# Two modulated layers: retention, attention and recurrence mixing, feed-forward blocks, final norm

A Trainium2 kernel in Tile, and a series of changes to it. Each change is traced through the code, then its result is given.

The kernel runs 256 tokens of stream `X` and 256 of stream `CTX` through modulated layers with model width 1024. Projections run on the TensorEngine as three matmuls each (`mm3`, `rows_mm3`) over operands split into a high and a low `F32R` part. The splits, norms and element-wise work are spread over the Vector, Scalar and GPSIMD engines. Modulation vectors come from `ada_first` for the first norm and from the `ada_v` generators, which `ada_some` advances between other work; `ada_finish` adds the bias and indicator rows and multiplies by the gain rows that `layout` prepared, transposes the result into `vec` and stores gate rows in `grow`. Buffers are slots shared by tag (`big`, `mid`, `sml`, the PSUM banks `ps`, `nr`, `at`), data dependencies are tracked automatically, and `in_order` fixes the instruction order on chosen engines.

## The inputs

The reference program's inputs, by name, type and shape:

~~~text
x: float32 [1, 256, 1024]
c: float32 [1, 1024]
ctx: float32 [1, 256, 1024]
c_ctx: float32 [1024]
ada_w: float32 [2, 1024, 6144]
ada_b: float32 [2, 6144]
norm_g: float32 [2, 4, 1024]
ret_w_in: float32 [1, 1024, 8192]
ret_w_out: float32 [1, 2048, 1024]
ret_decay_f: float32 [1, 4]
ret_decay_b: float32 [1, 4]
diff_w_in: float32 [1, 1024, 3072]
diff_w_out: float32 [1, 1024, 1024]
diff_lq1: float32 [1, 64]
diff_lk1: float32 [1, 64]
diff_lq2: float32 [1, 64]
diff_lk2: float32 [1, 64]
diff_subln: float32 [1, 128]
ffn_w_up: float32 [2, 1024, 5632]
ffn_conv_w: float32 [2, 3, 2816]
ffn_conv_b: float32 [2, 2816]
ffn_w_down: float32 [2, 2816, 1024]
rel_bias_2: float32 [32, 16]
norm_mix_g_2: float32 [1, 1024]
w_in_2: float32 [1, 1024, 7752]
conv_w_2: float32 [1, 4, 512]
conv_b_2: float32 [1, 512]
w_r_2: float32 [1, 8, 64, 64]
b_r_2: float32 [1, 512]
w_i_2: float32 [1, 8, 64, 64]
b_i_2: float32 [1, 512]
lru_lambda_2: float32 [1, 512]
w_pa_2: float32 [1, 512, 1024]
w_pb_2: float32 [1, 512, 1024]
w_pc_2: float32 [1, 512, 1024]
w_o_2: float32 [1, 1024, 1024]
norm_mlp_g_2: float32 [1, 1024]
w_up_2: float32 [1, 1024, 4096]
w_down_2: float32 [1, 4096, 1024]
final_norm_g_2: float32 [1024]
~~~

## The kernel

This version passes the check below. Parts that the changes do not touch are left out, as marked.

~~~python
import math
from contextlib import ExitStack, contextmanager
import numpy as np
import concourse.bass as bass
import concourse.tile as tile
from concourse import mybir
from concourse._compat import with_exitstack
F32 = mybir.dt.float32
F32R = mybir.dt.float32r
F16 = mybir.dt.float16
BF16 = mybir.dt.bfloat16
AF = mybir.ActivationFunctionType
ALU = mybir.AluOpType
AX = mybir.AxisListType
P = 128
D = 1024
KC = 8
NH = 4
EPS = 1e-6
NPAIR = 22
LAM_INIT = 0.8 - 0.6 * math.exp(-0.3)
NEG = -1e30
N_COPY = 23
CTX, X = 0, 1
DEBUG = {}
@with_exitstack
def block_kernel(ctx: ExitStack, tc: tile.TileContext, A, out):
    nc = tc.nc
    V, S, G, T = nc.vector, nc.scalar, nc.gpsimd, nc.tensor
    cst = ctx.enter_context(tc.tile_pool(name="cst", bufs=1))
    sp = ctx.enter_context(tc.tile_pool(name="sp", bufs=2))
    psp = ctx.enter_context(tc.tile_pool(name="psp", bufs=2, space=bass.MemoryType.PSUM))
    dp = ctx.enter_context(tc.tile_pool(name="dp", bufs=1, space=bass.MemoryType.DRAM))
    n_name = [0]
    def nm(base):
        n_name[0] += 1
        return f"{base}_{n_name[0]}"
    def big(shape, dt=F32):
        return sp.tile(shape, dt, tag="big", bufs=14, name=nm("big"))
    def mid(shape, dt=F32):
        return sp.tile(shape, dt, tag="mid", bufs=4, name=nm("mid"))
    def sml(shape, dt=F32):
        n = 1
        for d in shape[1:]:
            n *= d
        if n <= 256:
            return sp.tile(shape, dt, tag="s1", bufs=5, name=nm("s1"))
        return sp.tile(shape, dt, tag="sml", bufs=4, name=nm("sml"))
    def tiny(shape, dt=F32):
        return sp.tile(shape, dt, tag="tiny", bufs=8, name=nm("tiny"))
    def junk():
        return sp.tile([P, 512], BF16, tag="junk", bufs=1, name=nm("junk"))
    def bank():
        return psp.tile([P, 512], F32, tag="ps", bufs=2, name=nm("ps"))
    def nbank():
        return psp.tile([P, 512], F32, tag="nr", bufs=2, name=nm("nr"))
    def abank():
        return psp.tile([P, 512], F32, tag="at", bufs=4, name=nm("at"))
    def const(name, shape, dt=F32, make=None):
        t = cst.tile(shape, dt, name=name) if make is None else make(shape, dt)
        nc.sync.dma_start(t, A[name])
        return t
    def ph_a(shape, dt=F32):
        return sp.tile(shape, dt, tag="ph_a", bufs=1, name=nm("ph_a"))
    def ph_b(shape, dt=F32):
        return sp.tile(shape, dt, tag="ph_b", bufs=1, name=nm("ph_b"))
    def dump(key, ap):
        if key in DEBUG:
            nc.sync.dma_start(DEBUG[key], ap)
    def f32(ap):
        return ap.bitcast(F32)
    @contextmanager
    def in_order(*engines):
        traced = nc.cur_bb.bb.instructions
        last = traced[-1] if len(traced) else None
        yield
        start = 0 if last is None else next(k for k in reversed(range(len(traced))) if traced[k] is last) + 1
        only = [e.engine for e in engines]
        prev = {i.engine: i.name for i in traced[:start]}
        for i in traced[start:]:
            if only and i.engine not in only:
                continue
            if i.engine in prev:
                tc.add_manual_dep(i, prev[i.engine], mybir.DependencyInfo(
                    mybir.DependencyClass.NoSync, mybir.DependencyReason.DATA), reason="in_order")
            prev[i.engine] = i.name
    def load_w(src):
        st = sp.tile([P, 2048], F32, tag="st", bufs=2, name=nm("st"))
        nc.sync.dma_start(st, src)
        return st
    HELD, ROWS, ROWS_256 = 64, 0, 192
    def split_w(st, half, wide=0, at=HELD):
        if wide % 2:
            hl = big([P, 2, 1024], F32R)
        else:
            hl = sp.tile([P, 2048 + 64], F32R, tag="hl", bufs=5, name=nm("hl"))
            hl = hl[:, at // 4:at // 4 + 2048].rearrange("p (a c) -> p a c", a=2)
        src = st[:, 1024 * half:1024 * half + 1024]
        S.activation(hl[:, 0, :], src, AF.Copy)
        (G if wide // 2 else V).tensor_tensor(hl[:, 1, :], src, f32(hl[:, 0, :]), op=ALU.subtract)
        return hl
    def wchunks(src, wide=(0, 0), at=HELD):
        st = load_w(src)
        return [split_w(st, i, wide[i], at) for i in range(2)]
    def mm3(o, lh, ll, rh, rl, start, stop):
        T.matmul(o, lh, rh, start=start, stop=False)
        T.matmul(o, lh, rl, start=False, stop=False)
        T.matmul(o, ll, rh, start=False, stop=stop)
    cc = const("cc", [P, 54])
    ident = const("ident", [P, P])
    nhalf = cst.tile([P, 16], F32, name="nhalf")
    V.memset(nhalf, -0.5)
    def power(v, width=1):
        r = tiny([P, width])
        G.tensor_tensor(r, v, nhalf[:, 0:width], op=ALU.pow)
        return r
    def rms2(halves, n):
        ss = tiny([P, 2])
        for i in range(2):
            S.activation(junk()[:, 0:halves[i].shape[-1]], halves[i], AF.Square, scale=n ** -0.5,
                         accum_out=ss[:, i:i + 1])
        v = tiny([P, 1])
        V.tensor_scalar(v, ss[:, 0:1], ss[:, 1:2], EPS, op0=ALU.add, op1=ALU.add)
        return power(v)
    cs = cst.tile([P, 8, 2], F32, name="cs")
    S.activation(cs.rearrange("p k s -> p s k"), cc[:, 0:16].rearrange("p (s k) -> p s k", s=2), AF.Silu)
    cs32 = mid([P, 8, 32])
    V.memset(cs32, 0.0)
    V.tensor_copy(cs32[:, :, 0:2], cs)
    sel = cst.tile([P, 2, 32], F32, name="sel")
    V.memset(sel, 0.0)
    for i in range(2):
        V.memset(sel[:, i, i:i + 1], 1.0)
    vec = {}
    grow = dp.tile([2, 2, 2, D], F32, name="grow")
    def ada_finish(l, g, pa, r0):
        bg = mid([P, 2, 512])
        nc.sync.dma_start(bg, A["ada_bg"][l * 3 + g])
        gb = bg[:, 0, :]
        V.scalar_tensor_tensor(gb[r0:P], pa[r0:P], a_ind[r0:P, g:g + 1], gb[r0:P], op0=ALU.add, op1=ALU.add)
        V.tensor_tensor(gb, gb, bg[:, 1, :], op=ALU.mult)
        pt = nbank()
        for q in range(4):
            T.transpose(pt[:, 128 * q:128 * q + 128], gb[:, 128 * q:128 * q + 128], ident)
        vt = cst.tile([P, 2, 2, 2, 4], F32, name=f"vec{l}{g}")
        for s in range(2):
            V.tensor_copy(vt[:, s], pt.rearrange("p (q s j r) -> p s r j q", q=4, s=2, j=2, r=32)[:, s, 0:2])
        vec[l, g] = vt.rearrange("p s v j q -> p s (v j q)")
        if g > 0:
            for s in range(2):
                for j in range(2):
                    r = 32 * (2 * s + j) + g - 1
                    nc.sync.dma_start(grow[l, g - 1, s:s + 1, 512 * j:512 * j + 512], gb[r:r + 1, :])
    def ada_v(l, g):
        streams = (CTX, X) if l == 0 or g == 0 else (X,)
        pa = nbank()
        for half in range(2):
            acc = big([P, 2, 1024])
            for k in range(KC):
                t = mid([P, 1024])
                nc.sync.dma_start(t, A["ada_w"][(l * 3 + g - 1) * 8 + k][:, 1024 * half:1024 * half + 1024])
                for s in streams:
                    if k == 0:
                        V.tensor_scalar(acc[:, s, :], t, cs[:, k, s:s + 1], None, op0=ALU.mult)
                    else:
                        V.scalar_tensor_tensor(acc[:, s, :], t, cs[:, k, s:s + 1], acc[:, s, :],
                                               op0=ALU.mult, op1=ALU.add)
                yield
            for s in streams:
                for j in range(2):
                    r = 32 * (2 * s + j)
                    T.matmul(pa[r:r + 32, :], sel[:, half, :], acc[:, s, 512 * j:512 * j + 512],
                             start=(half == 0), stop=(half == 1))
            if half == 0:
                yield
        ada_finish(l, g, pa, 64 * streams[0])
        yield
    def gate_row(l, g, s):
        t = mid([P, D])
        a = grow[l, g - 1, s, :]
        nc.sync.dma_start(t, bass.AP(tensor=a.tensor, offset=a.offset, ap=[[0, P], [1, D]]))
        return t
    lgt = cc[:, 42:54]
    def softplus_neg(n_cols):
        z = cst.tile([P, n_cols], F32, name="sp_z")
        e = cst.tile([P, n_cols], F32, name="sp_e")
        d = cst.tile([P, n_cols], F32, name="sp_d")
        q = cst.tile([P, n_cols], F32, name="sp_q")
        V.tensor_scalar(z, lgt, -1.0, None, op0=ALU.mult)
        V.tensor_tensor(d, lgt, z, op=ALU.max)
        S.activation(e, d, AF.Exp, scale=-1.0)
        V.tensor_scalar(d, e, 2.0, None, op0=ALU.add)
        V.reciprocal(d, d)
        V.tensor_tensor(e, e, d, op=ALU.mult)
        V.tensor_tensor(d, e, e, op=ALU.mult)
        V.tensor_scalar(q, d, 1.0 / 17.0, 1.0 / 15.0, op0=ALU.mult, op1=ALU.add)
        for c in (13.0, 11.0, 9.0, 7.0, 5.0, 3.0, 1.0):
            V.tensor_tensor(q, q, d, op=ALU.mult)
            V.tensor_scalar(q, q, 1.0 / c, None, op0=ALU.add)
        V.tensor_tensor(q, q, e, op=ALU.mult)
        V.tensor_scalar(z, z, 0.0, None, op0=ALU.max)
        V.scalar_tensor_tensor(q, q, 2.0, z, op0=ALU.mult, op1=ALU.add)
        return q
    def load_first(half, b):
        st = big([P, KC, 256])
        nc.sync.dma_start(st, A["ada_first"][4 * half + b])
        return st
    first = [cst.tile([P, 2, KC], F32, name=f"first{half}") for half in range(2)]
    v_shift, v_scale = first
    def ada_first(half, b, w):
        pa = nbank()
        for k in range(KC):
            j = k % 4
            T.matmul(pa[32 * j:32 * j + 32, 0:256], cs32[:, k, :], w[:, k, :], start=(k < 4), stop=(k >= 4))
        sb = sml([P, 256])
        S.activation(sb, pa[:, 0:256], AF.Copy)
        yield
        pt = nbank()
        for m in range(2):
            T.matmul(pt[:, 2 * m:2 * m + 2], sb[:, 128 * m:128 * m + 128], cc[:, 40:42], start=True, stop=True)
        vt = first[half][:, :, 2 * b:2 * b + 2]
        o = 16 + 8 * half + 2 * b
        V.tensor_tensor(vt, pt[:, 0:4].rearrange("p (m s) -> p s m", m=2),
                        cc[:, o:o + 2].unsqueeze(1).to_broadcast([P, 2, 2]), op=ALU.add)
        if half == 1:
            V.scalar_tensor_tensor(vt, vt, 1.0, cc[:, 32 + 2 * b:34 + 2 * b].unsqueeze(1).to_broadcast([P, 2, 2]),
                                   op0=ALU.add, op1=ALU.mult)
        yield
    h = [None, None]
    def norm_tb(hs, tb, emit, bank_of=nbank, on_act=(False, True)):
        r = rms2([hs[:, tb, 0:512], hs[:, tb, 512:1024]], D)
        xn = [sml([P, 4, 128]) for _ in range(2)]
        for half in range(2):
            xf = xn[half].rearrange("p q t -> p (q t)")
            src = hs[:, tb, 512 * half:512 * half + 512]
            if on_act[half]:
                S.activation(xf, src, AF.Copy, scale=r)
            else:
                V.tensor_scalar(xf, src, r, None, op0=ALU.mult)
        def turn():
            for half in range(2):
                pt = bank_of()
                for q in range(4):
                    T.transpose(pt[:, 128 * q:128 * q + 128], xn[half][:, q, :], ident)
                emit(tb, half, pt, xn[half])
        return turn
    def scale_shift(o, i, k, scale_of, shift_of, on_act):
        if shift_of is None:
            if on_act:
                S.activation(o, i, AF.Copy, scale=scale_of(k))
            else:
                V.tensor_scalar(o, i, scale_of(k), None, op0=ALU.mult)
        elif on_act:
            S.activation(o, i, AF.Identity, bias=shift_of(k), scale=scale_of(k))
        else:
            V.tensor_scalar(o, i, scale_of(k), shift_of(k), op0=ALU.mult, op1=ALU.add)
    def norm_to_T(hs, scale_of, shift_of):
        uh = big([P, KC, 256], F32R)
        ul = big([P, KC, 256], F32R)
        def emit(tb, half, pt, u):
            for q in range(4):
                scale_shift(u[:, q, :], pt[:, 128 * q:128 * q + 128], 4 * half + q, scale_of, shift_of, q % 2 == 1)
            oh = uh[:, 4 * half:4 * half + 4, 128 * tb:128 * tb + 128]
            ol = ul[:, 4 * half:4 * half + 4, 128 * tb:128 * tb + 128]
            S.activation(oh, u, AF.Copy)
            V.tensor_tensor(ol, u, f32(oh), op=ALU.subtract)
        return lambda tb: norm_tb(hs, tb, emit), (uh, ul)
    def mod_T(l, which, s):
        if which == 0:
            v = vec[l, 0]
            return norm_to_T(h[s], lambda k: v[:, s, 8 + k:9 + k], lambda k: v[:, s, k:k + 1])
        v1, v2 = vec[l, 1], vec[l, 2]
        return norm_to_T(h[s], lambda k: v2[:, s, k:k + 1], lambda k: v1[:, s, 8 + k:9 + k])
    def residual(hs, tb, banks, grow_t):
        t = [sml([P, 512]) for _ in range(2)]
        r = rms2(banks, D)
        for n in range(2):
            V.tensor_tensor(t[n], banks[n], grow_t[:, 512 * n:512 * n + 512], op=ALU.mult)
        for n in range(2):
            sl = hs[:, tb, 512 * n:512 * n + 512]
            V.scalar_tensor_tensor(sl, t[n], r, sl, op0=ALU.mult, op1=ALU.add)
    SKEW, SK_LAST = 3, 3
# ... lines 283 to 285 left out
    AFTER = 0
    N_FIRST, FLUSH_UP, FLUSH_V = 3, 0, 0
    W_UP = (0, 0, 1, 1, 1, 2)
    W7, W13 = (1, 0, 3, 1), (0, 1, 1, 0)
    W_V = (0, 1, 1, 0)
    RET_BANKS = ((abank, bank), (abank, abank))
    UP_BANKS = ((3, 5), (5, 7))
    NEW_FIRST = (1, 0)
    OPENING = """
# ... lines 295 to 300 left out
    def rows_out(*args):
        for _ in rows_gen(*args):
            pass
    def rows_gen(srcs, nk, lhs, done, skew=0, n_big=0):
        acc = [[abank(), abank()] for _ in range(2)]
        def step(k, tb, hl, n):
            ah, al = lhs(k, tb)
            rows_mm3(acc[tb][n], ah, al, hl[:, 0, 512 * n:512 * n + 512],
                     hl[:, 1, 512 * n:512 * n + 512], k == 0, k == nk - 1)
        late = []
        wide = lambda k: nk - skew <= k < nk - skew + n_big
        for i, src in enumerate(srcs):
            for j, hl in enumerate(wchunks(src, (wide(2 * i), wide(2 * i + 1)), ROWS)):
                k = 2 * i + j
                for n in range(2):
# ... lines 316 to 321 left out
                yield
        after = done(0, acc[0])
        for n in range(2):
            for i, (k, hl) in enumerate(late):
                step(k, 1, hl, n)
                if n == 1 and i == AFTER and after:
# ... lines 328 to 332 left out
        if after:
            after()
        after = done(1, acc[1])
        if after:
            after()
    def rows_mm3(o, xh, xl, wh, wl, start, stop):
        T.matmul(o, xh, wh, start=start, stop=False)
        T.matmul(o, xh, wl, start=False, stop=False)
        T.matmul(o, xl, wh, start=False, stop=stop)
    pending = []
    def flush(n=100):
        while pending and n:
            pending.pop(0)()
            n -= 1
    def later(f):
        return lambda tb: pending.append(lambda: f(tb)())
    def first_now(f):
        def g(tb):
            turn = f(tb)
            if tb == 0:
                return turn
            pending.append(turn)
        return g
    def form_b(u, tb, ch, po):
        uh, ul = u
        for k in range(KC):
            cch, o = ch[k // 4], 256 * (k % 4)
            rows_mm3(po, uh[:, k, 128 * tb:128 * tb + 128], ul[:, k, 128 * tb:128 * tb + 128],
                     cch[:, 0, o:o + 256], cch[:, 1, o:o + 256], k == 0, k == KC - 1)
    def halves_first(u, srcs, evac, ahead):
        chs = [wchunks(src, W_UP[2 * i:2 * i + 2], ROWS_256) for i, src in enumerate(srcs)]
        for tb in range(2):
            for i, ch in enumerate(chs):
                pb = bank()
                form_b(u, tb, ch, pb[:, 0:256])
# ... lines 368 to 374 left out
    def behind(n, end):
        order = []
        for j in range(n):
            order += [n + j, j]
        return order + list(range(2 * n, end))
    def ffn(l, s, uT, nxt, skew, n_big=0):
        uh, ul = uT
        hid = []
        n_first = N_FIRST if l == 1 else 0
        if n_first:
            rows = big([P, n_first, 2, 256])
            ahead = halves_first(uT, [A["ffn_up"][l * NPAIR + j] for j in range(n_first)],
                                 lambda j, tb, pb: S.activation(rows[:, j, tb, :], pb, AF.Copy),
                                 A["ffn_up"][l * NPAIR + n_first])
        for j in behind(n_first, NPAIR):
            while j // 4 >= len(hid):
                hid.append(big([P, min(4, NPAIR - 4 * len(hid)), 2, 256], F32R))
            hd = hid[j // 4][:, j % 4]
            cw = fcw[l][:, j, :]
# ... lines 394 to 403 left out
            for part in (1, 0):
                for k in range(KC if j >= n_first else 0):
                    cch = (c0, c1)[k // 4]
                    o = 256 * (k % 4) + 128 * part
                    mm3(pv[:, 256 * part:256 * part + 256], cch[:, 0, o:o + 128], cch[:, 1, o:o + 128],
                        uh[:, k, :], ul[:, k, :], k == 0, k == KC - 1)
            t = sml([P, 256])
            V.tensor_scalar(t, pv[:, 256:512], cw[:, 1:2], cw[:, 3:4], op0=ALU.mult, op1=ALU.add)
            V.scalar_tensor_tensor(t[:, 1:256], pv[:, 256:511], cw[:, 0:1], t[:, 1:256], op0=ALU.mult, op1=ALU.add)
            V.scalar_tensor_tensor(t[:, 0:255], pv[:, 257:512], cw[:, 2:3], t[:, 0:255], op0=ALU.mult, op1=ALU.add)
            S.activation(t, t, AF.Silu)
            V.tensor_tensor(t, t, pv[:, 0:256], op=ALU.mult)
            S.activation(hd[:, 0, :], t, AF.Copy)
            V.tensor_tensor(hd[:, 1, :], t, f32(hd[:, 0, :]), op=ALU.subtract)
        g_t = gate_row(l, 2, s)
        def done(tb, banks):
            residual(h[s], tb, banks, g_t)
            return nxt(tb)
        rows_out([A["ffn_down"][l * 11 + i] for i in range(11)], NPAIR,
                 lambda k, tb: (hid[k // 4][:, k % 4, 0, 128 * tb:128 * tb + 128],
                                hid[k // 4][:, k % 4, 1, 128 * tb:128 * tb + 128]), done, skew, n_big)
    raw = [big([P, KC, 256]), big([P, KC, 256])]
    def raw_norm(s, tb):
        def emit(tb, half, pt, u):
            o = raw[s][:, 4 * half:4 * half + 4, 128 * tb:128 * tb + 128]
            ptv = pt.rearrange("p (q t) -> p q t", q=4)
            if half == 0:
                V.tensor_copy(o, ptv)
            else:
                S.activation(o, ptv, AF.Copy)
        return norm_tb(h[s], tb, emit, bank, (False, False))
    def mod_first(s, k, shift, u):
        uh, ul = u
        t = sml([P, 2, 256])
        for i in range(2):
            scale_shift(t[:, i, :], raw[s][:, k + i, :], k + i, lambda k: v_scale[:, s, k:k + 1],
                        (lambda k: v_shift[:, s, k:k + 1]) if shift else None, i == 1)
        S.activation(uh[:, k:k + 2], t, AF.Copy)
        V.tensor_tensor(ul[:, k:k + 2], t, f32(uh[:, k:k + 2]), op=ALU.subtract)
    def pair():
        return big([P, KC, 256], F32R), big([P, KC, 256], F32R)
    def qk_mm(pb, ch, m):
        for s in range(2):
            uh, ul = U[s]
            for k in range(KC):
                cch = ch[k // 4]
                o = 256 * (k % 4) + 128 * m
                mm3(pb[:, 256 * s:256 * s + 256], cch[:, 0, o:o + 128], cch[:, 1, o:o + 128],
                    uh[:, k, :], ul[:, k, :], k == 0, k == KC - 1)
    def shift_bias(ch):
        pa = nbank()
        for k in range(KC):
            j, o = k % 4, 256 * (k % 4)
            for part in range(2):
                T.matmul(pa[32 * j:32 * j + 32, 0:256], sh32[:, k, :], f32(ch[k // 4][:, part, o:o + 256]),
                         start=(k < 4 and part == 0), stop=(k >= 4 and part == 1))
        sb = sml([P, 256])
        S.activation(sb, pa[:, 0:256], AF.Copy)
        yield
        pt = nbank()
        for m in range(2):
            T.matmul(pt[:, 2 * m:2 * m + 2], sb[:, 128 * m:128 * m + 128], cc[:, 40:42], start=True, stop=True)
        b = tiny([P, 4])
        V.tensor_copy(b, pt[:, 0:4])
        yield b
    pairs_done = {}
    def qk_k(op, pb, ch, s, u, k0):
        uh, ul = u
        n = pairs_done[op] = pairs_done.get(op, 0) + 1
        for k in (k0, k0 + 1):
            for m in range(2):
                cch = ch[k // 4]
                o = 256 * (k % 4) + 128 * m
                mm3(pb[m][:, 256 * s:256 * s + 256], cch[:, 0, o:o + 128], cch[:, 1, o:o + 128],
                    uh[:, k, :], ul[:, k, :], n == 1 and k == k0, n == KC and k > k0)
    UA, U = [None, None], [None, None]
    opening = in_order()
# ... lines 481 to 489 left out
    def step(name):
        op, arg = name[0], name[1:]
        if op == "L":
# ... lines 493 to 497 left out
            else:
                n = "qkvw".index(arg[0])
                if arg[0] not in st_o:
                    st_o[arg[0]] = sp.tile([P, 2048], F32, tag="st", bufs=2, name=nm("st"))
# ... lines 502 to 513 left out
        elif op == "S":
            n = "v" if arg[0] == "w" else arg[0]
            ch_o[n].append(split_w(st_o[arg[0]], int(arg[1]), W_V[len(ch_o[n])] if n == "v" else 0, ROWS if n == "v" else HELD))
        elif op in "mu":
            s = "cx".index(arg[0])
# ... lines 519 to 525 left out
        elif op == "h":
            G.memset(sh32, 0.0)
            V.tensor_copy(sh32[:, :, 0:2], v_shift.rearrange("p s k -> p k s"))
        elif op == "b":
            ada[arg] = shift_bias(ch_o[arg])
# ... lines 531 to 541 left out
    lg = cst.tile([P, 8], F32, name="lg")
    V.tensor_scalar(lg, spl[:, 0:8], -1.0, None, op0=ALU.mult)
    a_ind = const("ada_ind", [P, 3])
    dump("u_ctx", f32(U[CTX][0]))
    fcw = [cst.tile([P, NPAIR, 4], F32, name=f"fcw{l}") for l in range(2)]
# ... lines 547 to 551 left out
    yscr = dp.tile([4, NH - 1, P, 512], F32, name="yscr")
    more_ada = [ada_v(l, g) for (l, g) in ((0, 1), (0, 2), (1, 0), (1, 1), (1, 2))]
    def ada_some(n):
        for _ in range(n):
            while more_ada:
                try:
                    next(more_ada[0])
                    break
                except StopIteration:
                    more_ada.pop(0)
    PSEG = {0: {0: [(0, 0, 0, 512)], 1: [(512, 128, 0, 384)], 2: [(896, 256, 0, 256)], 3: [(1152, 384, 0, 128)]},
            1: {0: [(0, 0, 384, 128), (128, 256, 128, 256)], 1: [(384, 0, 256, 256), (640, 256, 0, 256)],
                2: [(896, 256, 384, 128)], 3: [(1024, 256, 256, 256)]}}
    def pcol(d, jb, qb):
        for (c, p0, m0, w) in PSEG[d][jb]:
            if p0 <= 128 * qb < p0 + w:
                return c + 128 * qb - p0
        return None
    ada_late = 0
    ada_rate = ((1, 1, 1), (2, 1, 2), (1, 2, 1), (2, 3, 2))
    for hd in range(NH):
        base = hd * 8
        qk = big([P, 2, 2, 512])
        for which in range(2):
# ... lines 576 to 582 left out
            for m in range(2):
                if b is None:
                    qk_mm(pb[m], ch, m)
                    S.activation(dst[:, m, 0:256], pb[m][:, 0:256], AF.Copy)
                else:
                    S.activation(dst[:, m, 0:256], pb[m][:, 0:256], AF.Identity, bias=b[:, 2 * m:2 * m + 1])
                for i, tab in ((m, rtab[:, m]), (m + 2, rtab[:, 1 - m])):
# ... lines 590 to 592 left out
                    else:
                        V.scalar_tensor_tensor(t[i], pb[m][:, 256:512], b[:, 2 * m + 1:2 * m + 2], tab,
                                               op0=ALU.add, op1=ALU.mult)
            G.tensor_tensor(dst[:, 0, 256:512], t[0], t[1], op=ALU.subtract)
            G.tensor_tensor(dst[:, 1, 256:512], t[2], t[3], op=ALU.add)
        if hd == 0:
# ... lines 599 to 607 left out
        def rows512(i0, evac, ch=None):
            ch = ch or wchunks(A["ret_in"][base + i0], at=ROWS) + wchunks(A["ret_in"][base + i0 + 1], at=ROWS)
            for tb4 in range(4):
                uh, ul = U[tb4 // 2]
                cs_ = slice(128 * (tb4 % 2), 128 * (tb4 % 2) + 128)
                pb = bank()
                for k in range(KC):
                    o = 512 * (k % 2)
                    rows_mm3(pb, uh[:, k, cs_], ul[:, k, cs_], ch[k // 2][:, 0, o:o + 512],
                             ch[k // 2][:, 1, o:o + 512], k == 0, k == KC - 1)
                evac(tb4, pb)
                ada_some(ada_rate[hd][i0 // 2 - 1])
        def evac_v(tb4, pb):
            S.activation(vh[:, tb4, :], pb, AF.Copy)
            V.tensor_tensor(vl[:, tb4, :], pb, f32(vh[:, tb4, :]), op=ALU.subtract)
# ... lines 623 to 626 left out
        def pslice(d, c, w, part):
            if c < 896:
                return pp[d][:, part, c:c + w]
            o = 384 * d + c - 896
            return pp[2][:, part, o:o + w]
# ... lines 632 to 667 left out
    with in_order():
# ... lines 669 to 674 left out
        bscr = dp.tile([16, N_COPY, 383], F32, name="bscr")
        nc.sync.dma_start(bscr, btab[:, 0:383].unsqueeze(1).to_broadcast([16, N_COPY, 383]))
    yT_r = {}
    def y_feat(s, tb, hd, src):
        yh, yl = yT_r[s]
        pt = nbank()
        for q in range(4):
            T.transpose(pt[:, 128 * q:128 * q + 128], src[:, 128 * q:128 * q + 128], ident)
        ptv = pt.rearrange("p (q t) -> p q t", q=4)
        k0 = 4 * (hd % 2)
        oh = yh[hd // 2][:, k0:k0 + 4, 128 * tb:128 * tb + 128]
        ol = yl[hd // 2][:, k0:k0 + 4, 128 * tb:128 * tb + 128]
        S.activation(oh, ptv, AF.Copy)
        V.tensor_tensor(ol, ptv, f32(oh), op=ALU.subtract)
# ... lines 689 to 705 left out
        def done(tb, banks):
            residual(h[s], tb, banks, g_t)
            return nxt[0](tb)
        def mk():
            f, u = mod_T(0, 1, s)
            nxt[0] = f if s == CTX else later(f)
            nxt[1] = u
# ... lines 713 to 751 left out
    def heads_T(t, dst, pos):
        pt = nbank()
        for q in range(4):
            T.transpose(pt[:, 128 * q:128 * q + 128], t[:, 128 * q:128 * q + 128], ident)
        S.activation(dst[:, :, pos:pos + 128], pt.rearrange("p (q t) -> p q t", q=4), AF.Copy)
    def evac_k_ctx(g):
        def f(tb, pb):
            t = sml([P, 512])
            S.activation(t, pb, AF.Copy)
            pending.append(lambda: heads_T(t, kT[g], 256 + 128 * tb))
        return f
# ... lines 763 to 779 left out
    def ctx_k(g):
        return proj512(4 + 2 * g, uc, evac_k_ctx(g))
    def ctx_v(g):
        return proj512(8 + 2 * g, uc, lambda tb, pb: S.activation(vv[g][:, 2 + tb, :], pb, AF.Copy))
    with in_order():
# ... lines 785 to 788 left out
        lsum = cst.tile([P, 2], F32, name="lsum")
        V.tensor_reduce(lsum, lpr, axis=AX.X, op=ALU.add)
        lexp = cst.tile([P, 2], F32, name="lexp")
        S.activation(lexp, lsum, AF.Exp)
        nlam = cst.tile([P, 1], F32, name="nlam")
# ... lines 794 to 798 left out
    def x_k(g):
        return proj512(4 + 2 * g, ux, evac_rope(kT[g], slice(0, 4)))
    def x_v(g):
        return proj512(8 + 2 * g, ux, lambda tb, pb: S.activation(vv[g][:, tb, :], pb, AF.Copy))
    def x_q(g):
        return proj512(0 + 2 * g, ux, evac_rope(qT, slice(4 * g, 4 * g + 4)))
# ... lines 805 to 845 left out
    def pipeline(units, new=0):
        live = []
        units = list(units)
        while units or live:
            if units:
                live.append(units.pop(0))
            for u in (live[-1:] + live[:-1] if new else list(live)):
                try:
                    next(u)
                except StopIteration:
                    live.remove(u)
            yield
    def weave(*gens):
        gens = [list(g) for g in gens]
        while gens:
            for g in list(gens):
                for _ in range(g[1]):
                    try:
                        next(g[0])
                    except StopIteration:
                        gens.remove(g)
                        break
    def run(gen):
        for _ in gen:
            pass
    def chain(*gens):
        for g in gens:
            yield from g
# ... lines 874 to 880 left out
    def done(tb, banks):
        residual(h[X], tb, banks, g_t)
        return first_now(nf)(tb)
# ... lines 884 to 899 left out
    def projT(i, evac):
        c0, c1 = wchunks(A["mix_in"][i])
        pb = bank()
        for m in range(2):
            for k in range(KC):
                cch = (c0, c1)[k // 4]
                o = 256 * (k % 4) + 128 * m
                mm3(pb[:, 256 * m:256 * m + 256], cch[:, 0, o:o + 128], cch[:, 1, o:o + 128],
                    uh[:, k, :], ul[:, k, :], k == 0, k == KC - 1)
        evac(pb)
    def projT512(i, dst):
        for j in range(2):
            projT(i + j, lambda pb: S.activation(dst[:, 2 * j:2 * j + 2, :].rearrange("p a t -> p (a t)"), pb, AF.Copy))
            yield
    def projR512(ch, dst):
        for tb in range(2):
            cs_ = slice(128 * tb, 128 * tb + 128)
            pb = bank()
            for k in range(KC):
                o = 512 * (k % 2)
                rows_mm3(pb, uh[:, k, cs_], ul[:, k, cs_], ch[k // 2][:, 0, o:o + 512],
                         ch[k // 2][:, 1, o:o + 512], k == 0, k == KC - 1)
            S.activation(dst[:, tb, :], pb, AF.Copy)
            yield
# ... lines 924 to 941 left out
    wi = cst.tile([P, 2, 8], F32, name="wi")
# ... lines 943 to 989 left out
    def top_keys():
        for it in range(8):
            for qb in range(2):
                m8 = tiny([P, 8])
                V.max(m8, scores[qb])
                V.match_replace(scores[qb], m8, scores[qb], -3e38)
                yield
        for qb in range(2):
            V.tensor_scalar(pen[qb], scores[qb], -2e38, NEG, op0=ALU.is_gt, op1=ALU.mult)
        yield
    yT = {}
    qk2 = {}
    def qk_proj(br, q_i, k_i):
        qk2[br] = big([P, 2, 4, 256])
        yield from projT512(q_i, qk2[br][:, 0])
        yield from projT512(k_i, qk2[br][:, 1])
# ... lines 1006 to 1058 left out
    def attention(br):
        yT[br] = big([P, 2, 4, 256], F32R)
        yield from pipeline((attn_unit(br, h2, e, qb) for h2 in range(2) for e in range(2) for qb in range(2)), NEW_FIRST[br])
    flat = lambda t: t.rearrange("p a t -> p (a t)")
    gates = []
    def recurrence():
        with in_order():
            lruc = const("lruc", [P, 4, 8])
            gw = const("gw", [P, 2, 4, 128], F32, mid)
            hb = cst.tile([P, 2, 4], F32, name="hb")
            V.tensor_scalar(hb, lruc[:, :, 5:7].rearrange("p b c -> p c b"), 0.5, None, op0=ALU.mult)
            nsp = cst.tile([P, 4], F32, name="nsp")
# ... lines 1071 to 1106 left out
        def halves():
            with in_order():
                S.activation(yT[2][:, 0], xcv, AF.Copy)
                V.tensor_tensor(yT[2][:, 1], xcv, f32(yT[2][:, 0]), op=ALU.subtract)
        pending.append(halves)
    def gate_proj():
        gates.append(big([P, 8, 256]))
        for i in range(12):
            gd = gates[2 - i // 4][:, 2 * (i % 4):2 * (i % 4) + 2, :]
            projT(19 + i, lambda pb: S.activation(gd.rearrange("p a t -> p (a t)"), pb, AF.Tanh, scale=0.5))
            if i == 5:
                flush()
            yield
# ... lines 1120 to 1125 left out
    def next_p():
        if not pend:
            pend.extend(wchunks(A["mix_p"][nxt_p[0]]))
            nxt_p[0] += 1
        return pend.pop(0)
    for mp in range(4):
# ... lines 1132 to 1148 left out
        for q in range(2):
            t = ts_[q][0]
            G.tensor_tensor(t, t, ts_[q][2], op=ALU.add)
            md = mT[mp // 2][:, (2 * mp + q) % 4]
            S.activation(md[:, 0, :], t, AF.Copy, scale=0.5)
            V.scalar_tensor_tensor(md[:, 1, :], t, 0.5, f32(md[:, 0, :]), op0=ALU.mult, op1=ALU.subtract)
    nf, (uh, ul) = norm_to_T(h[X], lambda k: g2[:, 1, k:k + 1], None)
    def done(tb, banks):
        for n in range(2):
            sl = h[X][:, tb, 512 * n:512 * n + 512]
            V.tensor_tensor(sl, sl, banks[n], op=ALU.add)
        return first_now(nf)(tb)
    rows_out([A["mix_o"][i] for i in range(4)], 8,
             lambda k, tb: (mT[k // 4][:, k % 4, 0, 128 * tb:128 * tb + 128],
                            mT[k // 4][:, k % 4, 1, 128 * tb:128 * tb + 128]), done, SK3, NB3)
    dump("h_tm", h[X])
    hid = []
    rows = big([P, N_FIRST, 2, 256])
    def evac_rows(i, tb, pb):
        S.activation(rows[:, i, tb, :], pb, AF.Relu)
        V.tensor_tensor(rows[:, i, tb, :], rows[:, i, tb, :], rows[:, i, tb, :], op=ALU.mult)
    ahead = halves_first((uh, ul), [A["mlp_up"][i] for i in range(N_FIRST)], evac_rows, A["mlp_up"][N_FIRST])
    for i in behind(N_FIRST, 16):
        while i // 2 >= len(hid):
            hid.append(big([P, 4, 2, 256], F32R))
        if i < N_FIRST:
# ... lines 1175 to 1179 left out
            for e in range(2):
                hd = hid[(2 * i + e) // 4][:, (2 * i + e) % 4]
                S.activation(hd[:, 0, :], pb[:, 256 * e:256 * e + 256], AF.Copy)
                V.tensor_tensor(hd[:, 1, :], pb[:, 256 * e:256 * e + 256], f32(hd[:, 0, :]), op=ALU.subtract)
            continue
        def evac(pb):
            t = sml([P, 512])
            S.activation(t, pb, AF.Relu)
            t2 = sml([P, 2, 256])
            V.tensor_tensor(t2.rearrange("p a t -> p (a t)"), t, t, op=ALU.mult)
            for e in range(2):
                c = 2 * i + e
                hd = hid[c // 4][:, c % 4]
                S.activation(hd[:, 0, :], t2[:, e, :], AF.Copy)
                V.tensor_tensor(hd[:, 1, :], t2[:, e, :], f32(hd[:, 0, :]), op=ALU.subtract)
        c0, c1 = ahead if i == N_FIRST else wchunks(A["mlp_up"][i])
        pb = bank()
        for m in range(2):
            for k in range(KC):
                cch = (c0, c1)[k // 4]
                o = 256 * (k % 4) + 128 * m
                mm3(pb[:, 256 * m:256 * m + 256], cch[:, 0, o:o + 128], cch[:, 1, o:o + 128],
                    uh[:, k, :], ul[:, k, :], k == 0, k == KC - 1)
        evac(pb)
    fg = mid([P, D])
    nc.sync.dma_start(fg, A["fgain"])
    def done(tb, banks):
# ... lines 1207 to 1209 left out
        o = [sml([P, 512]) for _ in range(2)]
        for n, e in enumerate((G, V)):
            sl = slice(512 * n, 512 * n + 512)
            e.tensor_tensor(o[n], h[X][:, tb, sl], fg[:, sl], op=ALU.mult)
        r = rms2([h[X][:, tb, 0:512], h[X][:, tb, 512:1024]], D)
        V.tensor_scalar(o[0], o[0], r, None, op0=ALU.mult)
        S.activation(o[1], o[1], AF.Copy, scale=r)
        for n in range(2):
            nc.sync.dma_start(out[tb][:, 512 * n:512 * n + 512], o[n])
    rows_out([A["mlp_down"][i] for i in range(16)], 32,
             lambda k, tb: (hid[k // 4][:, k % 4, 0, 128 * tb:128 * tb + 128],
                            hid[k // 4][:, k % 4, 1, 128 * tb:128 * tb + 128]), done, SK_LAST)
def _tiles(w, cols, kgroup):
    K = w.shape[0]
    res = []
    for c in cols:
        wc = w[:, c]
        for k0 in range(0, K // P, kgroup):
            res.append(wc[k0 * P:(k0 + kgroup) * P].reshape(kgroup, P, -1).transpose(1, 0, 2).reshape(P, -1))
    return res
def _cols(start, width, n):
    return [np.arange(start + width * i, start + width * (i + 1)) for i in range(n)]
def _pvec(v):
    return v.reshape(-1, P).T
def layout(inp):
    I = {k: np.asarray(v) for k, v in inp.items()}
    f = np.float32
    L = {}
    tok = lambda a: np.ascontiguousarray(a.reshape(2, P, D).transpose(1, 0, 2))
    L["x"] = tok(I["x"][0])
    L["ctx"] = tok(I["ctx"][0])
    L["cc"] = np.concatenate([_pvec(I["c"][0]), _pvec(I["c_ctx"])], 1)
    L["ident"] = np.eye(P, dtype=f)
    L["ada_w"] = np.stack([I["ada_w"][l][k * P:(k + 1) * P, 2048 * g:2048 * g + 2048]
                           for l in range(2) for g in range(3) for k in range(8) if (l, g) != (0, 0)])
    L["ada_first"] = np.stack([I["ada_w"][0][:, 256 * b:256 * b + 256].reshape(KC, P, 256).transpose(1, 0, 2)
                               for b in range(8)])
    bg = np.zeros((6, P, 2, 512), f)
    ind = np.zeros((P, 3), f)
    ng = I["norm_g"]
    for l in range(2):
        plan = [[(None, 0), (ng[l, 0], 1)], [(ng[l, 1], 0), (None, 0)], [(ng[l, 2], 1), (ng[l, 3], 0)]]
        for g in range(3):
            for v in range(2):
                gv, one = plan[g][v]
                for j in range(2):
                    for s in range(2):
                        row = 32 * (2 * s + j) + v
                        o = 2048 * g + 1024 * v + 512 * j
                        bg[l * 3 + g, row, 0] = I["ada_b"][l][o:o + 512]
                        ind[row, g] = one
                        bg[l * 3 + g, row, 1] = 1.0 if gv is None else gv[512 * j:512 * j + 512]
    L["ada_bg"], L["ada_ind"] = bg, ind
    pick = np.zeros((P, 2), f)
    for r in range(P):
        if r % 32 < 2:
            pick[r, r % 32] = 1.0
    L["cc"] = np.concatenate([L["cc"][:, 8:16], L["cc"][:, 0:8], _pvec(I["ada_b"][0][0:1024]),
                              _pvec(I["ada_b"][0][1024:2048]), _pvec(I["norm_g"][0, 0]), pick], 1)
    w = I["ret_w_in"][0]
    tiles = []
    dA = np.concatenate([np.arange(0, 64), np.arange(128, 192)])
    perm = np.concatenate([dA, dA + 64])
    for hd in range(NH):
        tiles += _tiles(w, [hd * 256 + perm, 1024 + hd * 256 + perm], 8)
        for o in (2048, 4096, 6144):
            tiles += _tiles(w, [np.arange(o + hd * 512, o + hd * 512 + 512)], 4)
    L["ret_in"] = np.stack(tiles)
    L["ret_out"] = np.stack(_tiles(I["ret_w_out"][0], [np.arange(1024)], 2))
    fr = 10000.0 ** (-np.arange(0, 128, 2, dtype=np.float32) / np.float32(128))
    pos = np.arange(256)
    row, col = (pos // 64).astype(f), (pos % 64).astype(f)
    ang = np.concatenate([fr[:, None] * row[None], fr[:, None] * col[None]], 0).astype(f)
    L["rtab"] = np.stack([np.cos(ang).astype(f), np.sin(ang).astype(f)], 1)
    j = np.arange(P)[:, None]
    m = np.arange(512)[None]
    L["e_tab"] = np.stack([np.maximum(m - j, 0), np.maximum(j + 384 - m, 0)], 1).astype(np.float16)
    i = np.arange(P)[None]
# ... lines 1288 to 1303 left out
    fr = 10000.0 ** (-np.arange(0, 32, 2, dtype=np.float32) / np.float32(32))
    ar, ac = row[:, None] * fr[None], col[:, None] * fr[None]
    a64 = np.concatenate([ar, ar, ac, ac], 1).astype(f)
    sgn = np.concatenate([-np.ones(16), np.ones(16)] * 2).astype(f)
# ... lines 1308 to 1335 left out
    tiles = _tiles(kw, [np.arange(256)], 8)
    tA = lambda q: _tiles(w, _cols(off[q], 256, (off[q + 1] - off[q]) // 256), 8)
    tB = lambda q: _tiles(w, _cols(off[q], 512, 1), 4)
    tiles += tA(6) + tA(3) + tA(4) + tB(5) + tA(0) + tA(1) + tB(2) + tA(9) + tA(10) + tA(11)
    L["mix_in"] = np.stack(tiles)
# ... lines 1341 to 1358 left out
    gw = np.zeros((P, 2, 4, P), f)
    for wi, q in enumerate(("w_r_2", "w_i_2")):
        for b in range(8):
            o = 64 * (b % 2)
# ... lines 1363 to 1365 left out
def kernel(**inputs):
# ... lines 1367 to 1370 left out
    for name, a in layout(inputs).items():
        arrays[f"in_{name}_dram"] = a
        aps[name] = nc.dram_tensor(f"in_{name}_dram", a.shape, mybir.dt.from_np(a.dtype), kind="ExternalInput").ap()
    out = nc.dram_tensor("out_0_dram", (2, P, D), F32, kind="ExternalOutput").ap()
# ... lines 1375 to 1379 left out
~~~

## The check

Each version is built for the chip and then run in the instruction-level simulator with its race detector on. The run must end, and the outputs must be finite and agree with the reference within bounds. A version can fail by a data race (a PSUM bank conflict among them), a semaphore race, a deadlock, NaN or inf, wrong values, a read of memory that it has not written, or a refusal by the build. The simulator fills memory that was never written with NaN and refuses most reads of bytes that still belong to an earlier tile. Tile gives a tile its slot at its first write; tiles of one tag take their slots in the order in which the code first writes them, while other ready work may be reordered; a deadlock over slots is found when the kernel is built.

## Change 1, to the kernel above

~~~diff
--- before.py
+++ after.py
@@ -133,23 +133,23 @@
         V.memset(sel[:, i, i:i + 1], 1.0)
     vec = {}
     grow = dp.tile([2, 2, 2, D], F32, name="grow")
-    def ada_finish(l, g, pa, r0):
+    def ada_finish(l, g, pa):
         bg = mid([P, 2, 512])
         nc.sync.dma_start(bg, A["ada_bg"][l * 3 + g])
         gb = bg[:, 0, :]
-        V.scalar_tensor_tensor(gb[r0:P], pa[r0:P], a_ind[r0:P, g:g + 1], gb[r0:P], op0=ALU.add, op1=ALU.add)
+        V.scalar_tensor_tensor(gb, pa, a_ind[:, g:g + 1], gb, op0=ALU.add, op1=ALU.add)
         V.tensor_tensor(gb, gb, bg[:, 1, :], op=ALU.mult)
         pt = nbank()
         for q in range(4):
             T.transpose(pt[:, 128 * q:128 * q + 128], gb[:, 128 * q:128 * q + 128], ident)
-        vt = cst.tile([P, 2, 2, 2, 4], F32, name=f"vec{l}{g}")
-        for s in range(2):
-            V.tensor_copy(vt[:, s], pt.rearrange("p (q s j r) -> p s r j q", q=4, s=2, j=2, r=32)[:, s, 0:2])
-        vec[l, g] = vt.rearrange("p s v j q -> p s (v j q)")
+        vt = cst.tile([P, 2, 4, 4], F32, name=f"vec{l}{g}")
+        V.tensor_copy(vt, pt.rearrange("p (q j r) -> p r j q", q=4, j=4, r=32)[:, 0:2])
+        vec[l, g] = vt.rearrange("p s j q -> p s (j q)")
         if g > 0:
+            j0 = 0 if g == 1 else 2
             for s in range(2):
                 for j in range(2):
-                    r = 32 * (2 * s + j) + g - 1
+                    r = 32 * (j0 + j) + s
                     nc.sync.dma_start(grow[l, g - 1, s:s + 1, 512 * j:512 * j + 512], gb[r:r + 1, :])
     def ada_v(l, g):
         streams = (CTX, X) if l == 0 or g == 0 else (X,)
@@ -166,14 +166,14 @@
                         V.scalar_tensor_tensor(acc[:, s, :], t, cs[:, k, s:s + 1], acc[:, s, :],
                                                op0=ALU.mult, op1=ALU.add)
                 yield
-            for s in streams:
+            for i, s in enumerate(streams):
                 for j in range(2):
-                    r = 32 * (2 * s + j)
-                    T.matmul(pa[r:r + 32, :], sel[:, half, :], acc[:, s, 512 * j:512 * j + 512],
-                             start=(half == 0), stop=(half == 1))
+                    r = 32 * (2 * half + j)
+                    T.matmul(pa[r:r + 32, :], sel[:, s, :], acc[:, s, 512 * j:512 * j + 512],
+                             start=(i == 0), stop=(i == len(streams) - 1))
             if half == 0:
                 yield
-        ada_finish(l, g, pa, 64 * streams[0])
+        ada_finish(l, g, pa)
         yield
     def gate_row(l, g, s):
         t = mid([P, D])
@@ -1254,7 +1254,7 @@
                 gv, one = plan[g][v]
                 for j in range(2):
                     for s in range(2):
-                        row = 32 * (2 * s + j) + v
+                        row = 32 * (2 * v + j) + s
                         o = 2048 * g + 1024 * v + 512 * j
                         bg[l * 3 + g, row, 0] = I["ada_b"][l][o:o + 512]
                         ind[row, g] = one
~~~

The change regroups the rows of `pa` in `ada_v` by column half and `j`, with the stream picked by `sel` inside each 32-row group, and adapts `ada_finish` and `layout` to match. Two things are to be checked: whether every partition of `pa` is written with a correct `start` when `streams` is `(X,)`, and whether `ada_bg`, `ada_ind`, `vt` and `grow` all use the same row numbering.

Plane `s` of `sel` has ones in column `s` only, so a matmul with `sel[:, s, :]` puts the column sums of `acc[:, s, ...]` into row `s` of its 32-row group and zeros into the other 31. With `streams` equal to `(X,)` the loops still visit `r` = 0, 32, 64 and 96, each with `i == 0`, so all 128 partitions are written under a true `start`. With two streams CTX opens each group and X adds to it. The Trainium skill's PSUM page states that such an opening clears bits only in the bank's quadrants it writes, so the four groups do not disturb each other.

`half` selects columns from `1024 * half`, which is `v` in `layout`, where `row = 32 * (2 * v + j) + s` matches `r` plus `s`. `vt` takes row `32 * j + s` with `j` from 0 to 3, so its flat index is again 8v plus the feature chunk, as `mod_T` slices it. `grow` uses `j0` = 0 for `g` = 1 and 2 for `g` = 2, that is 2v for `v` = `g - 1`. Unfilled rows hold zeros, so the transposes see finite data.

Verdict: it passes the check.

Result: the version passed the check.

## Change 2, on top of change 1

~~~diff
--- before.py
+++ after.py
@@ -1254,7 +1254,7 @@
                 gv, one = plan[g][v]
                 for j in range(2):
                     for s in range(2):
-                        row = 32 * (2 * v + j) + s
+                        row = 32 * (2 * s + j) + v
                         o = 2048 * g + 1024 * v + 512 * j
                         bg[l * 3 + g, row, 0] = I["ada_b"][l][o:o + 512]
                         ind[row, g] = one
~~~

The change makes `layout` number the rows of `ada_bg` and `ada_ind` by stream, then `j`, with `v` inside each 32-row group. Two things are to be checked: whether each row of `pa` meets the bias, indicator and gain of its own column half and stream, and whether every row that `vt` and `grow` take from `gb` has a filled entry in `ada_bg`.

The matmuls put half `v`, piece `j`, stream `s` into row `32 * (2 * v + j) + s` of `pa`. `layout` now stores the entries for the same three indices at `32 * (2 * s + j) + v`. The two numbers agree only where `v == s`. X's half 0 sits in row `32 * j + 1`, where `ada_bg` and `ada_ind` hold stream 0, `v` = 1; CTX's half 1 sits in row `64 + 32 * j`, where they hold stream 1, `v` = 0.

Take `g` = 2, whose plan is `[(ng[l, 2], 1), (ng[l, 3], 0)]`. X's half 0 needs indicator 1, gain `ng[l, 2]` and the bias from 4096 + 512j. It meets indicator 0, gain `ng[l, 3]` and the bias from 5120 + 512j. `mod_T(0, 1, s)` uses exactly this row, `v2[:, s, k:k + 1]`, as the scale, so X's scale lacks its added 1.

The second place holds: the eight filled rows are rows 0 and 1 of each 32-row group, the same eight that `vt` reads and from which `grow` takes four per call. Everything is finite and initialised, so nothing is refused, and wrong scales and gates flow on into `h` and the output.

Verdict: it gives wrong values.

Result: the version gave wrong values.

~~~text
output 0 (1, 256, 1024): relative error 7.298e-01 (under 2e-2 is asked for); farthest at (0, 220, 591): -2.4348678588867188 for 1.3827908039093018
~~~

## Change 3, to the kernel above

~~~diff
--- before.py
+++ after.py
@@ -137,7 +137,7 @@
         bg = mid([P, 2, 512])
         nc.sync.dma_start(bg, A["ada_bg"][l * 3 + g])
         gb = bg[:, 0, :]
-        V.scalar_tensor_tensor(gb[r0:P], pa[r0:P], a_ind[r0:P, g:g + 1], gb[r0:P], op0=ALU.add, op1=ALU.add)
+        V.scalar_tensor_tensor(gb, pa, a_ind[:, g:g + 1], gb, op0=ALU.add, op1=ALU.add)
         V.tensor_tensor(gb, gb, bg[:, 1, :], op=ALU.mult)
         pt = nbank()
         for q in range(4):
~~~

The change makes the first `scalar_tensor_tensor` of `ada_finish` cover all 128 partitions of `gb`, `pa` and `a_ind` instead of those from `r0` on. Two things are to be checked: whether `ada_v` has written every partition of `pa` in each call, including those where `streams` is `(X,)`, and whether every row of `gb` that the transposes read is finite.

`streams` is `(X,)` for `(1, 1)` and `(1, 2)`, and `X` is 1, so `r = 32 * (2 * s + j)` takes only 64 and 96. In those calls the matmuls write `pa[64:128]`, and no instruction writes `pa[0:64]`. The list `more_ada` runs `(0, 1)`, `(0, 2)` and `(1, 0)` first; these have both streams and fill all four groups. The call for `(1, 1)` is therefore the first in which `V.scalar_tensor_tensor(gb, pa, ...)` reads 64 unwritten partitions.

`pa` comes from `nbank()`, tag `nr` with `bufs=2`. The three earlier calls alone passed six tiles through that tag, a `pa` and a `pt` each, all 128 partitions high. Rows 0 to 63 of the new `pa` thus still belong to an earlier `nr` tile, and the simulator refuses the read there.

At the second place, rows 0, 1, 32 and 33 of `gb`, the ones below 64 with a filled gain, would carry those leftovers into the transposes. On a chip, finite leftovers leave the X columns intact, so it is the simulator's ownership rule that is broken.

Verdict: it reads memory that it has not written, or goes out of bounds.

Result: the version read memory that it had not written, or went out of bounds.

~~~text
RuntimeError: Attempt to read data for psum tensor nr_505_3566 (id: 128) accessed memory that's potentially conflicting with
  - nr_409_2791 (line 56, id: 103)
~~~

## Change 4, on top of change 1

~~~diff
--- before.py
+++ after.py
@@ -434,6 +434,13 @@
         return norm_tb(h[s], tb, emit, bank, (False, False))
     def mod_first(s, k, shift, u):
         uh, ul = u
+        if not shift:
+            for i in range(2):
+                S.activation(uh[:, k + i], raw[s][:, k + i, :], AF.Copy, scale=v_scale[:, s, k + i:k + i + 1])
+            for i in range(2):
+                V.scalar_tensor_tensor(ul[:, k + i], raw[s][:, k + i, :], v_scale[:, s, k + i:k + i + 1],
+                                       f32(uh[:, k + i]), op0=ALU.mult, op1=ALU.subtract)
+            return
         t = sml([P, 2, 256])
         for i in range(2):
             scale_shift(t[:, i, :], raw[s][:, k + i, :], k + i, lambda k: v_scale[:, s, k:k + 1],
~~~

The change gives `mod_first` a separate path without shift that writes `uh` directly from `raw` and `v_scale` and forms `ul` with one fused instruction, without the `sml` tile. Two things are to be checked: whether `uh` plus `ul` still represents the scaled value to the needed precision, and whether the per-engine order fixed by `opening` remains free of a wait cycle over tile slots.

`S.activation(uh[:, k + i], ..., AF.Copy, scale=...)` stores `raw` times the `v_scale` column, rounded to `F32R`. `V.scalar_tensor_tensor` forms the same product and subtracts `f32(uh[:, k + i])`, the value actually stored. The Trainium skill's VectorE and ScalarE pages give both engines fp32 arithmetic, so `ul` is the remainder of an fp32 product against the stored `uh`, whatever the rounding of `uh` was. The sum of the two still represents the scaled value, as it did when `ul` was `t` minus `uh`.

In the version it starts from, the Scalar engine waited for the Vector engine's `t[:, 0, :]`, and the Vector engine then waited for `uh`. Now the Scalar instructions read only `raw` and `v_scale`, columns `k` and `k + 1`, which this call already read; of those two waits, only that of Vector on `uh` remains.

The dropped `t` had 512 elements per partition, so it was one of the four `sml` slots; without it a later `sml` tile waits on an older release. `uh` is still first written by Scalar, and `ul` after it by Vector. Each slot wait is unchanged or weaker, so no cycle arises.

Verdict: it passes the check.

Result: the version passed the check.
